# A change to a kernel

A Trainium2 kernel in Tile. Each change is traced through the code before it is run; then its result is given, and at the end why.

## The inputs

From the reference program:

~~~python
D_MODEL = 4096
BATCH = 1
SEQ = 256
DEPTH = 1
CHUNK = 64
N_LEFT_CHUNKS = 8
BAND = N_LEFT_CHUNKS + 1
A_WIDTH = D_MODEL // 2
A_HEAD_DIM = 128
A_HEADS = A_WIDTH // A_HEAD_DIM
REL_MAX = 128
REL_SIZE = REL_MAX + CHUNK
B_WIDTH = D_MODEL - A_WIDTH
POOL_WINDOWS = (2, 4, 8, 16)
B_GROUPS = len(POOL_WINDOWS)
B_GROUP_DIM = B_WIDTH // B_GROUPS
MIX_WIDTH = A_WIDTH + B_WIDTH
IN_COLS = 4 * A_WIDTH + 2 * B_WIDTH
XA_HEADS = 4
XA_HEAD_DIM = D_MODEL // 16
XA_WIDTH = XA_HEADS * XA_HEAD_DIM
N_MEM = 256
EPS = 1e-6
NEG_INF = -1e30
kernel_name = "hybrid_chunked_attn_multiscale_pool_block"
_drawn_inputs = setup_inputs
def setup_inputs(seed: int = 0) -> dict:
    key = jax.random.key(seed)
    ks = jax.random.split(key, 18)
    f32 = jnp.float32
    def nrm(k, shape, scale):
        return jax.random.normal(k, shape, f32) * scale
    def gain(k, shape):
        return 1.0 + 0.05 * jax.random.normal(k, shape, f32)
    return {
        "x": nrm(ks[0], (BATCH, SEQ, D_MODEL), 1.0),
        "mem": nrm(ks[1], (BATCH, N_MEM, D_MODEL), 1.0),
        "g_mix_pre": gain(ks[2], (DEPTH, D_MODEL)),
        "w_in": nrm(ks[3], (DEPTH, D_MODEL, IN_COLS), D_MODEL ** -0.5),
        "rel_bias": nrm(ks[4], (DEPTH, A_HEADS, REL_SIZE), 0.5),
        "w_pool": nrm(ks[5], (DEPTH, B_GROUPS, B_GROUP_DIM, B_GROUP_DIM), B_GROUP_DIM ** -0.5),
        "pool_scale": gain(ks[6], (DEPTH, B_WIDTH)),
        "w_out": nrm(ks[7], (DEPTH, MIX_WIDTH, D_MODEL), MIX_WIDTH ** -0.5),
        "g_mix_post": gain(ks[8], (DEPTH, D_MODEL)),
        "g_xa_pre": gain(ks[9], (DEPTH, D_MODEL)),
        "g_mem": gain(ks[10], (DEPTH, D_MODEL)),
        "w_xq": nrm(ks[11], (DEPTH, D_MODEL, XA_WIDTH), D_MODEL ** -0.5),
        "w_xk": nrm(ks[12], (DEPTH, D_MODEL, XA_WIDTH), D_MODEL ** -0.5),
        "w_xv": nrm(ks[13], (DEPTH, D_MODEL, XA_WIDTH), D_MODEL ** -0.5),
        "w_xo": nrm(ks[14], (DEPTH, XA_WIDTH, D_MODEL), XA_WIDTH ** -0.5),
        "g_xa_post": gain(ks[15], (DEPTH, D_MODEL)),
    }
def setup_inputs(seed=0):
    import zlib
    import numpy as np
    out = dict(_drawn_inputs(seed))
    spreads = {}
    factors = {}
    for name, (base, spread) in spreads.items():
        noise = np.random.default_rng([zlib.crc32(name.encode()), seed]).standard_normal(out[name].shape)
        drawn = base * np.exp(spread * noise) if base else spread * noise
        out[name] = __import__('jax').numpy.asarray(drawn.astype(out[name].dtype))
    for name, factor in factors.items():
        out[name] = (out[name] * factor).astype(out[name].dtype)
    return out
~~~

## The kernel

This version passes the check below. Parts that the changes do not touch are left out, as marked.

~~~python
from contextlib import ExitStack
import numpy as np
import concourse.bass as bass
import concourse.tile as tile
from concourse import mybir
from concourse._compat import with_exitstack
from concourse.masks import make_identity
F32 = mybir.dt.float32
F32R = mybir.dt.float32r
AF = mybir.ActivationFunctionType
OP = mybir.AluOpType
AX = mybir.AxisListType
P = 128
S = 256
D = 4096
KT = D // P
NH = 16
HD = 128
XH = 4
XHD = 256
CHUNK = 64
REL_MAX = 128
EPS = 1e-6
SUB = 1024
WINDOWS = (2, 4, 8, 16)
NEG_INF = -1e30
G_MIX_PRE, G_MIX_POST, G_XA_PRE, G_MEM, G_XA_POST = 0, 32, 64, 96, 128
POOL_SCALE = 160
INV_COUNT = 176
NVEC = INV_COUNT + 4 * 16
XO_HEAD = 6
TAIL = 8
PAIRS = ([p for g in range(4) for p in (("A", g), ("B", g))] + [("U", g) for g in range(4)]
         + [("O", m) for m in range(4)])
DIRECT = (("A", 0), ("O", 0))
FAST = {"in": (2, 4, 6, 8, 10, 12, 14), "out": (2, 4, 6, 8, 10, 12, 14)}
QUADS = KT // 2
POOL_AT = {7: 0, 9: 2}
def stage_of(pair):
    return "first" if pair == ("A", 0) else "out" if pair[0] == "O" else "in"
def fast_quads(pair):
    if pair in DIRECT:
        return ()
    f = FAST[stage_of(pair)]
    return tuple(c for c in f if c > 7) if pair == ("B", 0) else f
def plain_late(pair):
    return pair[0] == "O" or pair == ("B", 0)
def strips(pair):
    kind, j = pair
    a, b = {"A": (32, 48), "B": (0, 16), "U": (64, 80), "O": (0, 4)}[kind]
    w = 8 if kind == "O" else 4
    return [[o + w * j + c for c in range(4)] for o in (a, b)]
def plan():
    def cols(kind, c):
        return [[(kind, c, 8 * s + i) for i in range(8)] for s in range(KT // 8)]
    def strip(kind, g, k):
        return [(kind, g, k), (kind, g, k + 1)]
    def pool(g, c):
        return [[("pool", g, c + j, i) for j in range(2) for i in range(4)]]
    subs, meta = [], []
    def put(new):
        subs.extend(new)
        meta.extend([None] * len(new))
    for i, pair in enumerate(PAIRS):
        kind = "out" if pair[0] == "O" else "in"
        n1, n2 = strips(pair)
        for o in range(QUADS):
            if o in POOL_AT and i and PAIRS[i - 1][0] == "U":
                put(pool(PAIRS[i - 1][1], POOL_AT[o]))
            for half in range(2):
                subs.append([(kind, c, 2 * o + half) for c in n1 + n2])
                meta.append((pair, o, half))
    for k in range(0, KT, 2):
        put([[("xk", k)], [("xk", k + 1)], strip("xv", 0, k)])
# ... lines 75 to 85 left out
def stream_order():
    return plan()[0]
@with_exitstack
def block_kernel(ctx: ExitStack, tc: tile.TileContext, x, mem, ws, relb, vecs, out):
# ... lines 90 to 92 left out
    WB = 5
    RAWB = 4
    MB = 6
    const = ctx.enter_context(tc.tile_pool(name="const", bufs=1))
    wpool = ctx.enter_context(tc.tile_pool(name="wpool", bufs=1))
    com = ctx.enter_context(tc.tile_pool(name="com", bufs=1))
    scratch = ctx.enter_context(tc.tile_pool(name="scratch", bufs=1, space=bass.MemoryType.DRAM))
    psum = ctx.enter_context(tc.tile_pool(name="psum", bufs=1, space=bass.MemoryType.PSUM))
# ... lines 101 to 103 left out
    def bank(name):
        tag = free_banks.pop(0)
        t = psum.tile([P, 512], F32, tag=tag, name=name)
        owner[id(t)] = (tag, t)
        return t
    def done(t):
        free_banks.append(owner.pop(id(t))[0])
    def buf(tag, shape, name, dtype=F32, bufs=1):
        return com.tile(shape, dtype, tag=tag, name=name, bufs=bufs)
    tasks, firsts = {}, {}
    def at(i, f, *a):
        tasks.setdefault(i, []).append((f, a))
    def first_at(i, f, *a):
        firsts.setdefault(i, []).append((f, a))
    def pairs(ap):
        return ap.rearrange("p (a b) -> p a b", b=S)
    def tiles(ap):
        return ap.rearrange("p (a b) -> p a b", b=P)
    def tok(t):
        return slice(t * P, t * P + P)
    V, A, T_ = nc.vector, nc.scalar, nc.tensor
    tt = buf("T", [P, 1536], "tt")
    ev = {k: buf(f"e_{k}", [P, 512], f"e_{k}") for k in ("t", "u2", "u3", "c")}
    raws, Hs, Ls = {}, {}, {}
    held = {}
    def load_sub(s, cuts=1):
        if s < n:
            raws[s] = wpool.tile([P, SUB], F32, tag="raw", name="raw", bufs=RAWB)
            w = SUB // cuts
            for j in range(cuts):
                nc.sync.dma_start(raws[s][:, j * w:j * w + w], ws[s][:, j * w:j * w + w])
    def piece(src, cuts=1, to=None):
        w = src.shape[1]
        if to:
            h, l = to()
        else:
            h = wpool.tile([P, SUB], F32R, tag="wh", name="wh", bufs=WB)[:, :w]
            l = wpool.tile([P, SUB], F32R, tag="wl", name="wl", bufs=WB)[:, :w]
        for j in range(cuts):
            c = slice(j * w // cuts, (j + 1) * w // cuts)
            A.copy(h[:, c], src[:, c])
            V.tensor_sub(l[:, c], src[:, c], h[:, c].bitcast(F32))
        return h, l
    def fast(s):
        m = meta[s]
        return m[1] in fast_quads(m[0])
    def split_sub(s, cuts=1):
        Hs[s], Ls[s] = piece(raws.pop(s), cuts, held.get(s))
        load_sub(s + RAWB)
    def quad_sums(s):
        r1, r2 = raws[s], raws[s + 1]
        V.tensor_sub(tt[:, 0:512], r2[:, 512:], r1[:, 512:])
        V.tensor_sub(r1[:, 512:], r1[:, 512:], r1[:, :512])
    def quad_split(s):
        r1, r2 = raws.pop(s), raws.pop(s + 1)
        w = Hs[s] = {}
        w["b2"] = piece(r2)
        w["b1"] = piece(r1)
        t2 = tt[:, 512:1024]
        V.tensor_sub(t2, r2[:, 512:], r1[:, 512:])
        V.tensor_sub(tt[:, 1024:1536], r2[:, :512], t2)
        load_sub(s + RAWB)
        load_sub(s + RAWB + 1)
    def quad_rest(s):
        Hs[s]["t3"] = piece(tt[:, 0:1024])
        Hs[s]["t4"] = piece(tt[:, 1024:1536])
    jobs = {}
    for s in range(n):
        m = meta[s]
        wide = m and m[0] not in DIRECT
        if wide and fast(s):
            if m[2] == 0:
                for j, f in enumerate((quad_sums, quad_split, quad_rest)):
                    jobs.setdefault(s - 3 + j, []).append((f, (s,)))
        else:
            i = s - (2 if wide and m[1] > fast_quads(m[0])[0] else 3)
            jobs.setdefault(i, []).append((split_sub, (s, 1 if s else 2)))
    def split_act(dst, src, g):
        A.activation(dst[0], src, AF.Copy, scale=g)
        V.scalar_tensor_tensor(dst[1], src, g, dst[0].bitcast(F32), op0=OP.mult, op1=OP.subtract)
    def split_copy(h, l, src):
        A.copy(h, src)
        V.tensor_sub(l, src, h.bitcast(F32))
    class Rms:
        def __init__(self, name, acc, sqs, dg, R):
            self.name, self.acc, self.sqs, self.dg, self.R = name, acc, sqs, dg, R
            self.fresh, self.sq, self.i = True, None, 0
        def square(self, src):
            if self.fresh:
                A.activation(pairs(self.acc), src, AF.Square)
                self.fresh = False
            else:
                self.sq = pairs(self.sqs[self.i % 2])[:, :src.shape[1], :]
                self.i += 1
                A.activation(self.sq, src, AF.Square)
        def add(self):
            if self.sq is not None:
                a = pairs(self.acc)
                V.tensor_add(a, a, self.sq)
                self.sq = None
        def sums(self):
            self.p = bank("ms")
            src = pairs(self.acc)
            for t in range(2):
                for j in range(2):
                    T_.matmul(self.p[:, t:t + 1], src[:, j, tok(t)], ones[:, 0:1], start=t + j == 0, stop=j == 1,
                              skip_group_check=True)
        def root(self, src=None):
            v = const.tile([P, 2], F32, name=f"v_{self.name}")
            V.tensor_scalar(v, self.p[:, 0:2] if src is None else src, 1.0 / D, EPS, op0=OP.mult, op1=OP.add)
            if src is None:
                done(self.p)
            self.r = const.tile([P, 2], F32, name=f"r_{self.name}")
            nc.gpsimd.tensor_tensor(out=self.r, in0=v, in1=half, op=OP.pow)
            if self.dg is not None:
                V.tensor_mul(tiles(self.dg), ident[:, None, :].to_broadcast([P, 2, P]),
                             self.r[:, :, None].to_broadcast([P, 2, P]))
        def spread(self):
            self.q = bank("mr")
            T_.matmul(self.q[:, :S], ones, self.dg, start=True, stop=True)
        def keep(self):
            A.copy(self.R, self.q[:, :S])
            done(self.q)
        def all_at(self, i):
            at(i, self.sums)
            first_at(i + 1, self.root)
            if self.dg is not None:
                at(i + 2, self.spread)
                first_at(i + 3, self.keep)
    def mm_cols(acc, H, L, kk, X, first, last):
        w = slice(kk * P, kk * P + P)
        T_.matmul(acc, H[:, w], X, start=first, stop=last, skip_group_check=True)
        T_.matmul(acc[:, :S], L[:, w], X[:, :S], start=False, stop=last, skip_group_check=True)
    def mm_block(acc, xs, w, first, last):
        T_.matmul(acc, xs[0], w[0], start=first, stop=False)
        T_.matmul(acc, xs[1], w[0], start=False, stop=False)
        T_.matmul(acc, xs[0], w[1], start=False, stop=last)
    def mm_tokens(accs, H, L, w, X, first, last):
        for t in range(2):
            mm_block(accs[t], (X[:, tok(t)], X[:, S + t * P:S + t * P + P]), (H[:, w], L[:, w]), first, last)
    def gather(acc, dst, t):
        A.copy(t, acc[:, S:])
        V.tensor_add(dst, acc[:, :S], t)
        done(acc)
    accs = {}
    where = {}
    slot, first_slot, end_slot = {}, {}, {}
    for i, s in enumerate(subs):
        if meta[i]:
            slot[meta[i]] = i
            first_slot.setdefault(meta[i][0], i)
            end_slot[meta[i][0]] = i + 1
            continue
        for t in s:
            where.setdefault(t[:-1], {})[t[-1]] = i
    def begin(*key):
        return min(where[key].values())
    def end(*key):
        return max(where[key].values())
    HOME = {}
    APART = "in", 14
    for stage, units, homes in (
            ("in", (6, 7), (("Fb1", (0, 1, 3, 5)), ("Fb2", (7, 9)), ("Fa1", (2, 4, 6, 11, 13)),
                            ("Fa2", (8, 10, 12, 15, 14)))),
            ("out", (4, 8), (("Fb1", (0, 1, 2, 4)), ("Fb2", (3, 5, 7)), ("Fa1", (6, 8, 9, 10, 11)),
                             ("Fa2", (12, 13, 14, 15))))):
        for tag, cs in homes:
            o = 0
            for c in cs:
                HOME[stage, c] = tag, o, units[c in FAST[stage] and (stage, c) != APART]
                o += HOME[stage, c][2]
    for c in range(QUADS):
        HOME["first", c] = f"Fa{1 + c // 8}", 4 * (c % 8), 4
    forms = {tag: buf(tag, [P, 256 * u], tag, dtype=F32R)
             for tag, u in (("Fa1", 33), ("Fa2", 33), ("Fb1", 24), ("Fb2", 12))}
    PLACE = {
        "in": ("A12", "A22", "S4", "S1", "S2", "S3", "A11"),
        "out": ("A11", "A21", "A12", "A22", "S4", "S1", "S2", "S3"),
    }
    extra = {}
    def block(stage, c):
        tag, o, u = HOME[stage, c]
        f = forms[tag][:, 256 * o:256 * (o + u)]
        return tiles(f[:, :u * P]), tiles(f[:, u * P:])
    def unit(pair, c, half, name):
        stage = stage_of(pair)
        h, l = block(stage, c)
        if stage != "first" and c in FAST[stage]:
            if name in ("X1", "X2"):
                name = f"A{name[1]}{half + 1}"
            if stage == "in" and (name == "A21" or name == "A11" and (stage, c) == APART):
                return extra[c, name]
            u = PLACE[stage].index(name)
        else:
            u = ("X1", "X2", "D").index(name) + (3 if stage == "in" else 2) * half
        return h[:, u, :], l[:, u, :]
    def sums_of(a11, a21, a12, a22, dst):
        V.tensor_add(dst[:, 1, :], a21, a22)
        V.tensor_sub(dst[:, 2, :], dst[:, 1, :], a11)
        V.tensor_sub(dst[:, 3, :], a11, a21)
        V.tensor_sub(dst[:, 0, :], a12, dst[:, 2, :])
    def products(pair, o, half):
        if pair in DIRECT:
            return (("c11", "X1", 0), ("c21", "X2", 0), ("c12", "X1", 1), ("c22", "X2", 1))
        if o in fast_quads(pair):
            if half == 0:
                return (("P2", "A12", ("b2", 0)), ("P3", "S4", ("b2", 1)), ("P1", "A11", ("b1", 0)),
                        ("P5", "S1", ("b1", 1)))
            return ("P7", "S3", ("t3", 0)), ("P6", "S2", ("t3", 1)), ("P4", "A22", ("t4", 0))
        if plain_late(pair):
            return ("P2", "X1", 0), ("P4", "X2", 0), ("P3", "X1", 1), ("Q", "X2", 1)
        return ("P2", "X1", 0), ("P4", "X2", 0), ("P3", "D", 1), ("P5", "X2", 1)
    left = {}
    for pair in PAIRS:
        for o in range(QUADS):
            for half in range(2):
                for k, _, _ in products(pair, o, half):
                    left[pair, k] = left.get((pair, k), 0) + 1
    open_banks = {}
    def mm_pair(i):
        pair, o, half = meta[i]
        if fast(i):
            w = Hs.pop(i - 1) if half else Hs[i]
        else:
            w = Hs.pop(i), Ls.pop(i)
        for k, xname, wn in products(pair, o, half):
            key = pair, k
            start = key not in open_banks
            if start:
                open_banks[key] = bank(k)
            left[key] -= 1
            if fast(i):
# ... lines 336 to 339 left out
            c = slice(512 * wn, 512 * wn + 512)
            mm_block(open_banks[key], unit(pair, o, half, xname), (h[:, c], l[:, c]), start, left[key] == 0)
    def take(pair, k):
        assert left[pair, k] == 0
        b = open_banks.pop((pair, k))
        done(b)
        return b
    def result(pair):
        names = ("t", "u3", "u2", "c") if plain_late(pair) else ("t", "c", "u2", "u3")
        return dict(zip(("c11", "c21", "c12", "c22"), (ev[k] for k in names)))
    def early(pair):
        t, u2, u3, c = ev["t"], ev["u2"], ev["u3"], ev["c"]
        A.copy(t, take(pair, "P1"))
        V.tensor_add(u2, t, take(pair, "P6"))
        V.tensor_add(u3, u2, take(pair, "P7"))
        if plain_late(pair):
            p5 = take(pair, "P5")
            V.tensor_add(u2, u2, p5)
            V.tensor_add(c, u3, p5)
    def late1(pair):
        r, t, u2, u3, c = result(pair), ev["t"], ev["u2"], ev["u3"], ev["c"]
        if pair in DIRECT:
            for j, k in enumerate(("c11", "c21")):
                A.activation(r[k], take(pair, k), AF.Copy, scale=rx.r[:, j:j + 1] if pair == ("A", 0) else 1.0)
            return
        V.tensor_add(t, t, take(pair, "P2"))
        V.tensor_add(r["c21"], u3, take(pair, "P4"))
    def late2(pair):
        r, t, u2, u3, c = result(pair), ev["t"], ev["u2"], ev["u3"], ev["c"]
        if pair in DIRECT:
            for j, k in enumerate(("c12", "c22")):
                A.activation(r[k], take(pair, k), AF.Copy, scale=rx.r[:, j:j + 1] if pair == ("A", 0) else 1.0)
        elif plain_late(pair):
# ... lines 373 to 379 left out
    def turn(pair, k, dst, scale=1.0):
        src, p = result(pair)[k], bank("tn")
        for c in range(4):
            T_.transpose(p[:, c * P:(c + 1) * P], src[:, c * P:(c + 1) * P], ident)
        if scale == 1.0:
            A.copy(dst, tiles(p))
        else:
            A.activation(dst, tiles(p), AF.Copy, scale=scale)
        done(p)
    def gate(pair, k):
        g, th = result(pair)[k], hd["x7"][:, 512:]
        A.activation(th, g, AF.Tanh, scale=0.5)
        V.scalar_tensor_tensor(g, th, 1.0, g, op0=OP.add, op1=OP.mult)
    for pair in PAIRS:
        if pair not in DIRECT:
            at(slot[pair, fast_quads(pair)[-1], 1] + 1, early, pair)
        e = end_slot[pair]
        at(e, late1, pair)
        at(e + 1, late2, pair)
    xch = {}
    hd = {"x7": buf("X7", [P, 1024], "x7"), "x6": buf("X6", [P, 1024], "x6")}
    rx = Rms("x", ev["t"], (ev["u2"], ev["u3"]), hd["x7"][:, 0:256], hd["x7"][:, 256:512])
    def load_x(c, key, eng=None):
        xch[key, c] = pairs(tt[:, 512 * (c % 3):512 * (c % 3) + 512])
        (eng or nc.sync).dma_start(xch[key, c], x[c])
    def x_prep(c):
        h, l = block("first", c)
        for j in range(2):
            k = 2 * c + j
            split_act((h[:, 2 * j:2 * j + 2, :], l[:, 2 * j:2 * j + 2, :]), tiles(xch[0, c][:, j, :]),
                      gv[:, G_MIX_PRE + k:G_MIX_PRE + k + 1])
    def x_stat(c):
        rx.square(xch.pop((0, c)))
        rx.add()
    rx.all_at(KT // 2 - 1)
    def x_forms(c):
        src = xch.pop((1, c))
        ft = tiles(hd["ft"][c % 2])
        R = tiles(rx.R)
        spots = ((6, 8), (0, 2)) if c in FAST["in"] else ((0, 2), (3, 5))
        for j in range(2):
            k = 2 * c + j
            a, b = spots[j]
            V.scalar_tensor_tensor(ft[:, a:b, :], tiles(src[:, j, :]), gv[:, G_MIX_PRE + k:G_MIX_PRE + k + 1], R,
                                   op0=OP.mult, op1=OP.mult)
        if c in FAST["in"]:
            sums_of(ft[:, 6, :], ft[:, 7, :], ft[:, 0, :], ft[:, 1, :], ft[:, 2:6, :])
        else:
            q = ft[:, :6, :].rearrange("p (k f) b -> p k f b", f=3)
            V.tensor_sub(q[:, :, 2, :], q[:, :, 0, :], q[:, :, 1, :])
    def x_split(c):
        ft = tiles(hd["ft"][c % 2])
        h, l = block("in", c)
        split_copy(h, l, ft[:, :h.shape[1], :])
        if ("in", c) == APART:
            e = hd["x5"][:, 0, 256:512]
            extra[c, "A11"] = e[:, :P], e[:, P:]
            split_copy(*extra[c, "A11"], ft[:, 6, :])
        if c in FAST["in"] and c not in fast_quads(("B", 0)):
            j = FAST["in"].index(c)
            e = hd["extra"][:, 256 * j:256 * j + 256]
            extra[c, "A21"] = e[:, :P], e[:, P:]
            split_copy(*extra[c, "A21"], ft[:, 7, :])
    def x_buffers():
        hd["ft"] = [buf(tag, [P, 1024], "ft") for tag in ("X2", "X3")]
        hd["extra"] = buf("X4", [P, 1024], "extra", dtype=F32R)
        hd["x5"] = buf("X5", [P, 2, 512], "x5", dtype=F32R)
    first = KT // 2 + 3
    at(first - 3, x_buffers)
    for c in range(QUADS):
        i = first + (3 * c) // 2
        at(i - 3, load_x, c, 1)
        first_at(i, x_forms, c)
    for c in range(QUADS):
        first_at(first + (3 * c) // 2 + 1, x_split, c)
    def a_gates(hg):
        gate(("A", hg), "c12")
        gate(("A", hg), "c22")
    def a_keep(hg):
        r = result(("A", hg))
        if hg == 0:
            vs = buf("X0", [P, 1024], "vs", dtype=F32R)
            hd["vs"] = vs[:, :512], vs[:, 512:]
            hd["sg"] = buf("X1", [P, 4, S], "sg")
        split_copy(*hd["vs"], r["c11"])
        A.copy(hd["x6"][:, :512], r["c21"])
    def a_turn(hg, t):
        turn(("A", hg), ("c12", "c22")[t], hd["sg"][:, :, tok(t)], 0.5)
    def b_turn(hg, j):
        if hg == 0:
            hd["qk"[j]] = buf(("X2", "X3")[j], [P, 4, S], "qk"[j])
        for t in range(2):
            turn(("B", hg), f"c{t + 1}{j + 1}", hd["qk"[j]][:, :, tok(t)])
    def head_bias(h):
        nc.sync.dma_start(hd["x6"][:, 512:896], relb[h])
    def head_qk_split(h):
        if "hl" not in hd:
            hd["hl"] = buf("X4", [P, 2, 512], "ahl", dtype=F32R)
            hd["ql"] = hd["x5"][:, 0, :256]
        d, q = hd["hl"], hd["ql"]
        split_copy(d[:, 0, :S], d[:, 0, S:], hd["k"][:, h % 4, :])
        split_copy(q[:, :P], q[:, P:], hd["q"][:, h % 4, P:])
    def mm3(o, w, wl, x, xl, start, stop):
        T_.matmul(o, w, x, start=start, stop=False, skip_group_check=True)
        T_.matmul(o, w, xl, start=False, stop=False, skip_group_check=True)
        T_.matmul(o, wl, x, start=False, stop=stop, skip_group_check=True)
    def head_scores(h):
        p, d, q = bank("sc"), hd["hl"], hd["ql"]
        T_.matmul(p[:, 0:P], hd["q"][:, h % 4, 0:P], hd["k"][:, h % 4, 0:P], start=True, stop=False,
                  skip_group_check=True)
        mm3(p[:, P:384], q[:, :P], q[:, P:], d[:, 0, :S], d[:, 0, S:], False, True)
        hd["s", h] = p
    parts = (slice(0, P), slice(P, 384))
    def head_max(h):
        e, p = hd["x7"][:, :384], hd.pop(("s", h))
        V.scalar_tensor_tensor(e, p[:, :384], HD ** -0.5, hd["x6"][:, 512:896], op0=OP.mult, op1=OP.add)
        done(p)
        st = buf("st", [P, 8], "st", bufs=2)
        for t, c in enumerate(parts):
            V.reduce_max(st[:, t:t + 1], e[:, c], axis=AX.X)
        V.tensor_scalar(st[:, 2:4], st[:, 0:2], -1.0, None, op0=OP.mult)
        hd["p", h] = e, st
    def head_exp(h):
        e, st = hd["p", h]
        for t, c in enumerate(parts):
            A.activation(e[:, c], e[:, c], AF.Exp, bias=st[:, 2 + t:3 + t], accum_out=st[:, 4 + t:5 + t])
    def head_soft(h):
        e, st = hd.pop(("p", h))
        V.reciprocal(st[:, 6:8], st[:, 4:6])
        for t, c in enumerate(parts):
            A.activation(e[:, c], e[:, c], AF.Copy, scale=st[:, 6 + t:7 + t])
        hd["p", h] = e
    def head_turn(h):
        p, e = bank("pt"), hd.pop(("p", h))
        for j in range(3):
            T_.transpose(p[:, j * P:(j + 1) * P], e[:, j * P:(j + 1) * P], ident)
        hd["pt", h] = p
    def head_turned(h):
        p = hd.pop(("pt", h))
        A.copy(hd["x7"][:, 128:512], p[:, :384])
        done(p)
    def head_pt_split(h):
        split_copy(hd["hl"][:, 1, :S], hd["hl"][:, 1, S:], hd["x7"][:, 128:384])
    def head_att(h):
        p, vs, d = bank("at"), hd["vs"], hd["hl"]
        c = slice((h % 4) * P, (h % 4) * P + P)
        mm3(p[:, :S], vs[0][:, c], vs[1][:, c], d[:, 1, :S], d[:, 1, S:], True, False)
        T_.matmul(p[:, P:S], hd["x6"][:, c], hd["x7"][:, 384:512], start=False, stop=True, skip_group_check=True)
        hd["at", h] = p
    yd = scratch.tile([QUADS, P, 2, S], F32, name="yd")
    def head_y(h):
        p = hd.pop(("at", h))
        y = hd["sg"][:, h % 4, :]
        V.tensor_mul(y, p[:, :S], y)
        done(p)
    def y_store(kt, src, j):
        nc.sync.dma_start(yd[kt // 2][:, kt % 2, :], hd[src][:, j, :])
    for hg in range(4):
        e = end_slot["A", hg]
        at(e + (3 if hg else 11), a_gates, hg)
        at(e + (6 if hg else 13), a_keep, hg)
        for t in range(2):
            at(e + (10 if hg else 13) + 2 * t, a_turn, hg, t)
        e = end_slot["B", hg]
        at(e + 2, b_turn, hg, 0)
        at(e + 3, b_turn, hg, 1)
        for j in range(4):
            h, o = 4 * hg + j, e + 6 + 7 * j
            at(o - 3, head_bias, h)
            at(o - 2, head_qk_split, h)
            at(o, head_scores, h)
            first_at(o + 1, head_max, h)
            at(o + 2, head_exp, h)
            first_at(o + 3, head_soft, h)
            at(o + 5, head_turn, h)
            first_at(o + 6, head_turned, h)
            at(o + 6, head_pt_split, h)
            at(o + 9, head_att, h)
            at(o + 10, head_y, h)
            at(o + 12, y_store, h, "sg", j)
    pg = {}
    def pool_u(g):
        if g == 0:
            for k, tag in (("u", "X2"), ("w", "X3")):
                pg[k] = buf(tag, [P, 4, S + 16], k)
                V.memset(pg[k][:, :, 0:16], 0.0)
            pg["d"] = [hd["hl"], None]
        for t in range(2):
            turn(("U", g), f"c{t + 1}1", pg["u"][:, :, 16 + t * P:16 + t * P + P])
    def pool_sum(g, b, j):
        step, o = 1 << j, 2 * (1 - j % 2)
        src = pg["w"][:, o:o + 2, :] if j else pg["u"][:, 2 * b:2 * b + 2, :]
        o = 2 * (j % 2)
        V.tensor_add(pg["w"][:, o:o + 2, 16:], src[:, :, 16:], src[:, :, 16 - step:S + 16 - step])
    def pool_d(g, b):
        u = pg["u"][:, 2 * b:2 * b + 2, :]
        o = 2 * (g % 2)
        w = pg["w"][:, o:o + 2, :]
        f = buf("f", [P, 2, 16], "f")
        ic = gv[:, INV_COUNT + 16 * g:INV_COUNT + 16 * g + 16][:, None, :].to_broadcast([P, 2, 16])
        V.tensor_mul(f, w[:, :, 16:32], ic)
        d = w[:, :, 16:]
        V.scalar_tensor_tensor(d, d, 1.0 / WINDOWS[g], u[:, :, 16:], op0=OP.mult, op1=OP.subtract)
        V.tensor_sub(d[:, :, 0:16], f, u[:, :, 16:32])
        if b and g in (0, 3):
            pg["d"][1] = buf("X5" if g else "X0", [P, 2, 512], "d1", dtype=F32R)
        hl = pg["d"][b]
        A.copy(hl[:, :, :S], d)
    def pool_rest(g, b):
        hl, o = pg["d"][b], 2 * (g % 2)
        V.tensor_sub(hl[:, :, S:], pg["w"][:, o:o + 2, 16:], hl[:, :, :S].bitcast(F32))
    def pool_turn(g, t):
        turn(("U", g), ("c12", "c22")[t], hd["sg"][:, :, tok(t)], 0.5)
    def pool_y(g, c):
        p = accs.pop(("pool", g, c))
        for j in range(2):
            y = hd["sg"][:, c + j, :]
            k = POOL_SCALE + 4 * g + c + j
            V.scalar_tensor_tensor(y, p[:, j * S:j * S + S], gv[:, k:k + 1], y, op0=OP.mult, op1=OP.mult)
        done(p)
    for g in range(4):
        e = end_slot["U", g]
        at(e + 2, pool_u, g)
        for b in range(2):
            i = e + 3 + 4 * b
            for j in range(g + 1):
                at(i + j // 2, pool_sum, g, b, j)
            at(i + 2, pool_d, g, b)
            at(i + 3, pool_rest, g, b)
            at(e + 3 + 2 * b, gate, ("U", g), ("c12", "c22")[b])
# ... lines 610 to 615 left out
    def load_y(c):
        if c < 4 and c % 2 == 0:
            hd["yin", c // 2] = buf(("X0", "X6")[c // 2], [P, 2, 2, S], "yin")
        ych[c] = hd["yin", c % 4 // 2][:, c % 2, :, :]
        nc.sync.dma_start(ych[c], yd[c])
    def y_sums(c):
        u = ych[c].rearrange("p a (t b) -> p (a t) b", b=P)
        ych[c] = [u]
        if c in FAST["out"]:
            t = tiles(tt[:, 512 * (c // 2 % 2):512 * (c // 2 % 2) + 512])
            sums_of(u[:, 0, :], u[:, 1, :], u[:, 2, :], u[:, 3, :], t)
            ych[c].append(t)
    def y_round(c):
        for j, t in enumerate(ych[c]):
            A.copy(block("out", c)[0][:, 4 * j:4 * j + 4, :], t)
    def y_rest(c):
        h, l = block("out", c)
        for j, t in enumerate(ych.pop(c)):
            V.tensor_sub(l[:, 4 * j:4 * j + 4, :], t, h[:, 4 * j:4 * j + 4, :].bitcast(F32))
    for c in range(QUADS):
# ... lines 636 to 641 left out
    ssq = const.tile([P, 2, 8], F32, name="ssq")
    def x2(k, m=1):
        return x2t[k // 4][:, k % 4:k % 4 + m, :]
    def o_turn(m, s):
        if m == 0 and s == 0:
            x2t.extend(buf(f"X{j}", [P, 4, S], f"x2_{j}") for j in range(8))
        for t in range(2):
            turn(("O", m), f"c{t + 1}{s + 1}", x2t[2 * m + s][:, :, tok(t)])
    def o_sq(m, s):
        for t in range(2):
            b = result(("O", m))[f"c{t + 1}{s + 1}"]
            A.activation(b, b, AF.Square, accum_out=ssq[:, t, 2 * m + s:2 * m + s + 1])
# ... lines 654 to 658 left out
    e_out = end_slot["O", 3] - 1
    ry = Rms("y", None, None, tt[:, 768:1024], ev["c"][:, 0:256])
    def y_root():
        s = const.tile([P, 2], F32, name="s_y")
        V.reduce_sum(s, ssq, axis=AX.X)
        ry.root(s)
# ... lines 665 to 668 left out
    def late_buffers():
        lc = late["lc"] = buf("Fb1", [P, 6144], "lc")
        late["k"] = [pairs(lc[:, 1024 * j:1024 * j + 1024]) for j in range(2)]
        late["v"] = [pairs(lc[:, 2048 + 1024 * j:2048 + 1024 * j + 1024]) for j in range(2)]
        late["qe"] = pairs(lc[:, 4096:5120]).rearrange("p (a b) c -> p a (b c)", b=2)
        late["xt"] = [lc[:, 5120 + 512 * j:5120 + 512 * j + 512] for j in range(2)]
        rm.acc, rm.sqs = lc[:, 3072:3584], (lc[:, 3584:4096], lc[:, 4096:4608])
        late["m"] = buf("Fb2", [P, MB, 512], "mhl", dtype=F32R)
    mch, mHL = {}, {}
    rm = Rms("m", None, None, None, None)
    count = [0]
    def load_m(c, j):
        if j and c % 4 > 1:
            mch[c] = pairs(ev[("u2", "u3")[c % 2]])
        else:
            mch[c] = late["v"][j][:, 2 * (c % 2):2 * (c % 2) + 2, :]
        nc.sync.dma_start(mch[c], mem[c])
    def m_prep(kt, stat):
        mHL[kt] = late["m"][:, count[0] % MB, :]
        count[0] += 1
        split_act((mHL[kt][:, :S], mHL[kt][:, S:]), mch[kt // 2][:, kt % 2, :], gv[:, G_MEM + kt:G_MEM + kt + 1])
        if kt % 2:
            c = mch.pop(kt // 2)
            if stat:
                rm.square(c)
    def m_pass(slots, home, stat=False):
        for kt, i, j in slots:
            if kt % 2 == 0:
                at(j, load_m, kt // 2, home)
            at(i, m_prep, kt, stat)
            if stat and kt % 2:
                at(i + 1, rm.add)
    uses = sorted(where["xk",].items())
    at(uses[0][1] - 8, late_buffers)
    m_pass([(k, i - 3, i - 6) for k, i in uses], 0, True)
    rm.all_at(uses[-1][1])
    m_pass([(k, i - 2, i - 6) for k, i in sorted(where["xv", 1].items())], 1)
    kv = {}
    def xk_keep(j):
        a = accs["xk",][j]
        kv["kt"] = late["xt"][j % 2]
        A.activation(kv["kt"], a, AF.Copy, scale=rm.r[:, j // 2:j // 2 + 1])
        done(a)
    def xk_turn(j):
        t, s = divmod(j, 2)
        p = bank("kp")
        for c in range(4):
            T_.transpose(p[:, c * P:(c + 1) * P], kv["kt"][:, c * P:(c + 1) * P], ident)
        A.copy(late["k"][s][:, :, tok(t)], tiles(p))
        done(p)
    def xv_keep(s):
        for t, a in enumerate(accs.pop(("xv", s))):
            A.activation(late["v"][s][:, 2 * t:2 * t + 2, :], pairs(a), AF.Copy, scale=rm.r[:, t:t + 1])
            done(a)
# ... lines 723 to 729 left out
    def h2HL(k):
        return h2[k // 16][:, k % 16, :]
    def load_x2(c):
        t = late["k"][c // 2 % 2]
        for j in range(2):
            x2c[c + j] = t[:, 2 * j:2 * j + 2, :]
            nc.sync.dma_start(x2c[c + j], x[c + j])
    def x2_sum(c):
        if c == 0:
            for j in range(2):
                h2[j] = buf(f"Fa{j + 1}", [P, 16, 512], "h2HL", dtype=F32R)
        for k in (2 * c, 2 * c + 1):
            V.scalar_tensor_tensor(x2(k)[:, 0, :], x2(k)[:, 0, :], gv[:, G_MIX_POST + k:G_MIX_POST + k + 1], ry.R,
                                   op0=OP.mult, op1=OP.mult)
        V.tensor_add(x2(2 * c, 2), x2(2 * c, 2), x2c.pop(c))
    def x2_split(c):
        r2.square(x2(2 * c, 2))
        for k in (2 * c, 2 * c + 1):
            split_act((h2HL(k)[:, :S], h2HL(k)[:, S:]), x2(k)[:, 0, :], gv[:, G_XA_PRE + k:G_XA_PRE + k + 1])
        r2.add()
# ... lines 750 to 759 left out
    def scaled(key, dst, R):
        s = tt[:, 512:768]
        gather(accs.pop(key), s, tt[:, 0:256])
        V.tensor_mul(dst, s, R.R)
    def xq_keep(c):
        scaled(("xq", c), late["qe"][:, 0, (c % 2) * S:(c % 2) * S + S], r2)
    sc = XHD ** -0.5
    def xa_scores(h):
        p, q, k = bank("xs"), pairs(late["qe"][:, 0, :]), late["k"][h // 2]
        for i in range(2):
            for j in range(2):
                T_.matmul(p[:, i * S:(i + 1) * S], q[:, j, i * P:(i + 1) * P], k[:, 2 * (h % 2) + j, :],
                          start=j == 0, stop=j == 1)
        xa["s", h] = p
    def xa_max(h):
        xa["st"] = buf("st", [P, 8], "xst", bufs=2)
        V.reduce_max(xa["st"][:, 0:2], pairs(xa["s", h]), axis=AX.X)
        V.tensor_scalar(xa["st"][:, 2:4], xa["st"][:, 0:2], -sc, None, op0=OP.mult)
    def xa_exp(h):
        p, e, st = xa.pop(("s", h)), pairs(late["qe"][:, 1, :]), xa["st"]
        for i in range(2):
            A.activation(e[:, i, :], p[:, i * S:(i + 1) * S], AF.Exp, bias=st[:, 2 + i:3 + i], scale=sc,
                         accum_out=st[:, 4 + i:5 + i])
        done(p)
        xa["e", h] = e, st
    def xa_soft(h):
        e, st = xa.pop(("e", h))
        V.reciprocal(st[:, 6:8], st[:, 4:6])
        for i in range(2):
            V.tensor_scalar(e[:, i, :], e[:, i, :], st[:, 6 + i:7 + i], None, op0=OP.mult)
        xa["p", h] = e
    def xa_turn(h):
        p, e = bank("xt"), xa.pop(("p", h))
        for j in range(2):
            for i in range(2):
                T_.transpose(p[:, j * S + i * P:j * S + (i + 1) * P], e[:, i, j * P:(j + 1) * P], ident)
        xa["pt", h] = p
    def xa_turned(h):
        t, p = pairs(late["xt"][h % 2]), xa.pop(("pt", h))
        A.copy(t, pairs(p))
        done(p)
        xa["pt", h] = t
    def xa_att(h):
        p, t = bank("xat"), xa.pop(("pt", h))
        for d in range(2):
            for j in range(2):
                v = late["v"][h // 2][:, 2 * j + h % 2, d * P:(d + 1) * P]
                T_.matmul(p[:, d * S:(d + 1) * S], v, t[:, j, :], start=j == 0, stop=j == 1)
        xa["at", h] = p
    def xa_out(h):
        if h == 0:
            xa["o"] = buf("Fa2", [P, 16, 512], "xoHL", dtype=F32R)
        a = xa.pop(("at", h))
        p, o = pairs(a), xa["o"][:, 2 * h:2 * h + 2, :]
        A.copy(o[:, :, :S], p)
        V.tensor_sub(o[:, :, S:], p, o[:, :, :S].bitcast(F32))
        done(a)
# ... lines 817 to 836 left out
    for h in (2, 3):
        at(e + 2, xa_att, h)
        first_at(e + 3, xa_out, h)
    rz = Rms("z", tt[:, 1024:1536], (ev["u2"], ev["u3"]), None, None)
    y2 = {}
    def xo_keep(c):
        if c == 0:
            y2["y"] = buf("Fa1", [P, KT, S], "y2")
        gather(accs.pop(("xo", c)), y2["y"][:, c, :], tt[:, 256 * (c % 2):256 * (c % 2) + 256])
    def xo_sq(c):
        rz.square(y2["y"][:, c:c + 2, :])
    def xo_add(c):
        rz.add()
        for k in (c, c + 1):
            V.tensor_scalar(y2["y"][:, k, :], y2["y"][:, k, :], gv[:, G_XA_POST + k:G_XA_POST + k + 1], None,
                            op0=OP.mult)
    first_tail = KT - TAIL
# ... lines 854 to 859 left out
    def hold_upper(j):
        r = xa["o"][:, 8 + 4 * j:12 + 4 * j, :].rearrange("p a b -> p (a b)")
        return r[:, :SUB], r[:, SUB:]
    def hold_forms():
        r = buf("Fb2", [P, 2, SUB], "wtail", dtype=F32R)
        return r[:, 0, :], r[:, 1, :]
    for j in range(2):
# ... lines 867 to 869 left out
    zs = const.tile([P, 2, 2], F32, name="zs")
    def tail_base():
        rz.sums()
        z["base"] = const.tile([P, 2], F32, name="z_base")
        V.tensor_scalar(z["base"], rz.p[:, 0:2], 1.0 / D, EPS, op0=OP.mult, op1=OP.add)
        done(rz.p)
    def tail_stat(t, j):
        A.activation(ev["u2"], accs["xo", j, t] if t and j else ev["tc"[j]], AF.Square, accum_out=zs[:, t, j:j + 1])
        b = z["b"] = z["base"][:, t:t + 1] if j == 0 else z["b"]
        v = const.tile([P, 1], F32, name=f"v_z{t}{j}")
        V.tensor_scalar(v, zs[:, t, j:j + 1], 1.0 / D, b, op0=OP.mult, op1=OP.add)
        z["b"] = v
    def tail_root(t):
        r = z["r", t] = const.tile([P, 1], F32, name=f"r_z{t}")
        nc.gpsimd.tensor_tensor(out=r, in0=z["b"], in1=half[:, 0:1], op=OP.pow)
        V.tensor_scalar(tt[:, 768:896], ident, r[:, 0:1], None, op0=OP.mult)
    def tail_spread(t):
        z["q", t] = bank("mr")
        T_.matmul(z["q", t][:, :P], ones, tt[:, 768:896], start=True, stop=True)
    def tail_copy(t, j):
        a = accs.pop(("xo", j, t))
        A.copy(ev["tc"[j]], a)
        done(a)
    def tail_turn(t, j):
        p = z["p", j] = bank("tn")
        for c in range(4):
            T_.transpose(p[:, c * P:(c + 1) * P], ev["tc"[j]][:, c * P:(c + 1) * P], ident)
    def tail_gain(t, j):
        p = z.pop(("p", j))
        for c in range(4):
            k = first_tail + 4 * j + c
            V.tensor_scalar(y2["y"][:, k, tok(t)], p[:, c * P:(c + 1) * P], gv[:, G_XA_POST + k:G_XA_POST + k + 1],
                            None, op0=OP.mult)
        done(p)
    def tail_scale(t, a, b):
        y = y2["y"][:, a:b, tok(t)]
        V.tensor_mul(y, y, z["q", t][:, :P][:, None, :].to_broadcast([P, b - a, P]))
        if b == (first_tail if t else KT):
            done(z["q", t])
    def tail_out(t, eng, a, b):
        y = y2["y"][:, a:b, tok(t)]
        eng.tensor_add(y, y, x2(a, b - a)[:, :, tok(t)])
        (nc.scalar if t and eng is nc.gpsimd else nc.sync).dma_start(out[:, a:b, tok(t)], y)
    def tail_last(j):
        a, e = accs.pop(("xo", j, 1), None), ev["tc"[j]]
        A.activation(e, e if a is None else a, AF.Copy, scale=z["r", 1])
        if a is not None:
            done(a)
    def tail_end(j):
        p = z.pop(("p", j))
        a = first_tail + 4 * j
        for c in range(4):
            V.scalar_tensor_tensor(y2["y"][:, a + c, tok(1)], p[:, c * P:(c + 1) * P],
                                   gv[:, G_XA_POST + a + c:G_XA_POST + a + c + 1], x2(a + c)[:, 0, tok(1)],
                                   op0=OP.mult, op1=OP.add)
        done(p)
        nc.sync.dma_start(out[:, a:a + 4, tok(1)], y2["y"][:, a:a + 4, tok(1)])
# ... lines 927 to 962 left out
    def mm_tail(i):
        t = int(i >= n)
        s = i - t * TAIL
        j, k = divmod(s - (n - TAIL), TAIL // 2)
        if k == 0:
            accs["xo", j, t] = bank("xo")
        for kk in range(2):
            X, w = xa["o"][:, 2 * k + kk, :], slice(512 * kk, 512 * kk + 512)
            mm_block(accs["xo", j, t], (X[:, tok(t)], X[:, S + t * P:S + t * P + P]), (Hs[s][:, w], Ls[s][:, w]),
                     k + kk == 0, k == TAIL // 2 - 1 and kk == 1)
    def mm_pool(key, H, L, kk, kt):
        c = key[2]
        if c % 2 == 0 and kt == 0:
            accs[key] = bank("pool")
        acc = accs["pool", key[1], c - c % 2][:, S * (c % 2):S * (c % 2) + S]
        X, w = pg["d"][kt // 2][:, kt % 2, :], slice(kk * P, kk * P + P)
        for j, (a, b) in enumerate(((H, X[:, :S]), (H, X[:, S:]), (L, X[:, :S]))):
            T_.matmul(acc, a[:, w], b, start=kt + j == 0, stop=kt == 3 and j == 2, skip_group_check=True)
    def mm(i):
# ... lines 982 to 985 left out
        H, L = Hs.pop(i), Ls.pop(i)
        for kk, t in enumerate(subs[i]):
# ... lines 988 to 999 left out
            else:
                if kind == "xq":
                    X = h2HL(kt)
                else:
                    X = xa["o"][:, kt, :]
                mm_cols(accs[key], H, L, kk, X, first, last)
    gv = const.tile([P, NVEC], F32, name="gv")
# ... lines 1007 to 1013 left out
    ident = const.tile([P, P], F32, name="ident")
    make_identity(nc, ident)
    ones = const.tile([P, P], F32, name="ones")
    V.memset(ones, 1.0)
    half = const.tile([P, 2], F32, name="half")
    V.memset(half, -0.5)
    A.activation(const.tile([P, 2], F32, name="warm"), half, AF.Exp)
# ... lines 1021 to 1044 left out
    def cols(a):
        return np.ascontiguousarray(a.reshape(a.shape[0] // P, P, -1))
# ... lines 1047 to 1051 left out
    tiles = {"in": w_in, "out": w_out, "xq": w_xq, "xo": w_xo}
# ... lines 1053 to 1070 left out
def bias_tiles(rel_bias):
    def tile_of(q0, nk):
        q, k = q0 + np.arange(P)[:, None], np.arange(nk)[None, :]
        b = rel_bias[0][:, np.clip(q - k, -(CHUNK - 1), REL_MAX) + CHUNK - 1]
        return np.where((k // CHUNK <= q // CHUNK)[None], b, np.float32(NEG_INF))
    return np.ascontiguousarray(np.concatenate([tile_of(0, P), tile_of(P, S)], axis=2).astype(np.float32))
def kernel(**inputs):
# ... lines 1078 to 1080 left out
    def tokens(a):
        t = a[0].T.reshape(KT // 2, 2, P, S)
        return np.ascontiguousarray(t.transpose(0, 2, 1, 3))
# ... lines 1084 to 1098 left out
    args = [nc.dram_tensor(k, a.shape, mybir.dt.from_np(a.dtype), kind="ExternalInput").ap() for k, a in arrays.items()]
    args.append(nc.dram_tensor("out_dram", (P, KT, S), F32, kind="ExternalOutput").ap())
# ... lines 1101 to 1106 left out
~~~

## The check

Each version is built for the chip and then run in the instruction-level simulator with its race detector on. The run must end, and the outputs must be finite and agree with the reference within bounds. A version can fail by a data race, a semaphore race, a deadlock, NaN or inf, wrong values, a read of memory that it has not written, or a refusal by the build. The simulator fills memory that was never written with NaN and refuses most reads of bytes that still belong to an earlier tile. Tile gives a tile its slot at its first write; tiles of one tag take their slots in the order in which the code first writes them, while other ready work may be reordered; a deadlock over slots is found when the kernel is built.

## Change 1, to the kernel above

~~~diff
--- before.py
+++ after.py
@@ -42,7 +42,11 @@
     if pair in DIRECT:
         return ()
     f = FAST[stage_of(pair)]
-    return tuple(c for c in f if c > 7) if pair == ("B", 0) else f
+    if pair == ("B", 0):
+        return tuple(c for c in f if c > 7)
+    if pair in (("U", 1), ("U", 2), ("U", 3)):
+        return tuple(c for c in f if c != 6)
+    return f
 def plain_late(pair):
     return pair[0] == "O" or pair == ("B", 0)
 def strips(pair):
@@ -262,6 +266,8 @@
         return max(where[key].values())
     HOME = {}
     APART = "in", 14
+    EXTRA = {(2, "A21"): ("X4", 0), (4, "A21"): ("X4", 1), (6, "A21"): ("X5", 0), (6, "D1"): ("X5", 1),
+             (14, "A11"): ("X5", 2)}
     for stage, units, homes in (
             ("in", (6, 7), (("Fb1", (0, 1, 3, 5)), ("Fb2", (7, 9)), ("Fa1", (2, 4, 6, 11, 13)),
                             ("Fa2", (8, 10, 12, 15, 14)))),
@@ -291,7 +297,9 @@
         if stage != "first" and c in FAST[stage]:
             if name in ("X1", "X2"):
                 name = f"A{name[1]}{half + 1}"
-            if stage == "in" and (name == "A21" or name == "A11" and (stage, c) == APART):
+            if name == "D":
+                name = ("S3", "D1")[half]
+            if stage == "in" and (c, name) in extra:
                 return extra[c, name]
             u = PLACE[stage].index(name)
         else:
@@ -431,19 +439,18 @@
         ft = tiles(hd["ft"][c % 2])
         h, l = block("in", c)
         split_copy(h, l, ft[:, :h.shape[1], :])
-        if ("in", c) == APART:
-            e = hd["x5"][:, 0, 256:512]
-            extra[c, "A11"] = e[:, :P], e[:, P:]
-            split_copy(*extra[c, "A11"], ft[:, 6, :])
-        if c in FAST["in"] and c not in fast_quads(("B", 0)):
-            j = FAST["in"].index(c)
-            e = hd["extra"][:, 256 * j:256 * j + 256]
-            extra[c, "A21"] = e[:, :P], e[:, P:]
-            split_copy(*extra[c, "A21"], ft[:, 7, :])
+        for k, (name, u) in enumerate((("A21", 7), ("A11", 6), ("D1", 2))):
+            if (c, name) in EXTRA:
+                tag, o = EXTRA[c, name]
+                e = hd[tag][:, 256 * o:256 * o + 256]
+                extra[c, name] = e[:, :P], e[:, P:]
+                if name == "D1":
+                    V.tensor_sub(ft[:, u, :], ft[:, 0, :], ft[:, 1, :])
+                split_copy(*extra[c, name], ft[:, u, :])
     def x_buffers():
         hd["ft"] = [buf(tag, [P, 1024], "ft") for tag in ("X2", "X3")]
-        hd["extra"] = buf("X4", [P, 1024], "extra", dtype=F32R)
-        hd["x5"] = buf("X5", [P, 2, 512], "x5", dtype=F32R)
+        for tag in ("X4", "X5"):
+            hd[tag] = buf(tag, [P, 1024], f"extra{tag[1]}", dtype=F32R)
     first = KT // 2 + 3
     at(first - 3, x_buffers)
     for c in range(QUADS):
@@ -458,11 +465,10 @@
     def a_keep(hg):
         r = result(("A", hg))
         if hg == 0:
-            vs = buf("X0", [P, 1024], "vs", dtype=F32R)
-            hd["vs"] = vs[:, :512], vs[:, 512:]
+            hd["v"] = buf("X0", [P, 1024], "v")[:, :512], hd["x6"][:, :512]
             hd["sg"] = buf("X1", [P, 4, S], "sg")
-        split_copy(*hd["vs"], r["c11"])
-        A.copy(hd["x6"][:, :512], r["c21"])
+        for t in range(2):
+            A.copy(hd["v"][t], r[f"c{t + 1}1"])
     def a_turn(hg, t):
         turn(("A", hg), ("c12", "c22")[t], hd["sg"][:, :, tok(t)], 0.5)
     def b_turn(hg, j):
@@ -472,22 +478,10 @@
             turn(("B", hg), f"c{t + 1}{j + 1}", hd["qk"[j]][:, :, tok(t)])
     def head_bias(h):
         nc.sync.dma_start(hd["x6"][:, 512:896], relb[h])
-    def head_qk_split(h):
-        if "hl" not in hd:
-            hd["hl"] = buf("X4", [P, 2, 512], "ahl", dtype=F32R)
-            hd["ql"] = hd["x5"][:, 0, :256]
-        d, q = hd["hl"], hd["ql"]
-        split_copy(d[:, 0, :S], d[:, 0, S:], hd["k"][:, h % 4, :])
-        split_copy(q[:, :P], q[:, P:], hd["q"][:, h % 4, P:])
-    def mm3(o, w, wl, x, xl, start, stop):
-        T_.matmul(o, w, x, start=start, stop=False, skip_group_check=True)
-        T_.matmul(o, w, xl, start=False, stop=False, skip_group_check=True)
-        T_.matmul(o, wl, x, start=False, stop=stop, skip_group_check=True)
     def head_scores(h):
-        p, d, q = bank("sc"), hd["hl"], hd["ql"]
-        T_.matmul(p[:, 0:P], hd["q"][:, h % 4, 0:P], hd["k"][:, h % 4, 0:P], start=True, stop=False,
-                  skip_group_check=True)
-        mm3(p[:, P:384], q[:, :P], q[:, P:], d[:, 0, :S], d[:, 0, S:], False, True)
+        p, q, k = bank("sc"), hd["q"][:, h % 4, :], hd["k"][:, h % 4, :]
+        T_.matmul(p[:, 0:P], q[:, 0:P], k[:, 0:P], start=True, stop=False, skip_group_check=True)
+        T_.matmul(p[:, P:384], q[:, P:], k, start=False, stop=True, skip_group_check=True)
         hd["s", h] = p
     parts = (slice(0, P), slice(P, 384))
     def head_max(h):
@@ -516,15 +510,15 @@
         hd["pt", h] = p
     def head_turned(h):
         p = hd.pop(("pt", h))
-        A.copy(hd["x7"][:, 128:512], p[:, :384])
+        if h == 0:
+            hd["t"] = buf("X4", [P, 1024], "ptc")[:, :384]
+        A.copy(hd["t"], p[:, :384])
         done(p)
-    def head_pt_split(h):
-        split_copy(hd["hl"][:, 1, :S], hd["hl"][:, 1, S:], hd["x7"][:, 128:384])
     def head_att(h):
-        p, vs, d = bank("at"), hd["vs"], hd["hl"]
+        p, v, t = bank("at"), hd["v"], hd["t"]
         c = slice((h % 4) * P, (h % 4) * P + P)
-        mm3(p[:, :S], vs[0][:, c], vs[1][:, c], d[:, 1, :S], d[:, 1, S:], True, False)
-        T_.matmul(p[:, P:S], hd["x6"][:, c], hd["x7"][:, 384:512], start=False, stop=True, skip_group_check=True)
+        T_.matmul(p[:, :S], v[0][:, c], t[:, :S], start=True, stop=False, skip_group_check=True)
+        T_.matmul(p[:, P:S], v[1][:, c], t[:, S:], start=False, stop=True, skip_group_check=True)
         hd["at", h] = p
     yd = scratch.tile([QUADS, P, 2, S], F32, name="yd")
     def head_y(h):
@@ -546,14 +540,12 @@
         for j in range(4):
             h, o = 4 * hg + j, e + 6 + 7 * j
             at(o - 3, head_bias, h)
-            at(o - 2, head_qk_split, h)
             at(o, head_scores, h)
             first_at(o + 1, head_max, h)
             at(o + 2, head_exp, h)
             first_at(o + 3, head_soft, h)
             at(o + 5, head_turn, h)
             first_at(o + 6, head_turned, h)
-            at(o + 6, head_pt_split, h)
             at(o + 9, head_att, h)
             at(o + 10, head_y, h)
             at(o + 12, y_store, h, "sg", j)
@@ -563,7 +555,7 @@
             for k, tag in (("u", "X2"), ("w", "X3")):
                 pg[k] = buf(tag, [P, 4, S + 16], k)
                 V.memset(pg[k][:, :, 0:16], 0.0)
-            pg["d"] = [hd["hl"], None]
+            pg["d"] = [None, None]
         for t in range(2):
             turn(("U", g), f"c{t + 1}1", pg["u"][:, :, 16 + t * P:16 + t * P + P])
     def pool_sum(g, b, j):
@@ -581,8 +573,8 @@
         d = w[:, :, 16:]
         V.scalar_tensor_tensor(d, d, 1.0 / WINDOWS[g], u[:, :, 16:], op0=OP.mult, op1=OP.subtract)
         V.tensor_sub(d[:, :, 0:16], f, u[:, :, 16:32])
-        if b and g in (0, 3):
-            pg["d"][1] = buf("X5" if g else "X0", [P, 2, 512], "d1", dtype=F32R)
+        if g == 0 or b and g == 3:
+            pg["d"][b] = buf("X5" if g else ("X4", "X0")[b], [P, 2, 512], f"d{b}", dtype=F32R)
         hl = pg["d"][b]
         A.copy(hl[:, :, :S], d)
     def pool_rest(g, b):
~~~

### Trace

1. The diff in order.
 - `fast_quads`: U1, U2, U3 drop quad 6.
 - `EXTRA`: a table of 256-column spots in tags X4 and X5.
 - `unit`: "D" becomes S3 or D1, and the lookup is by `(c, name) in extra`.
 - `x_split`: writes the extras from the table, with the new D1. `x_buffers`: X4 and X5 become flat [P,1024] F32R tiles.
 - `a_keep`: V is kept as F32 in X0 and X6.
 - `head_qk_split`, `mm3`, `head_pt_split`: removed. Scores and attention use F32 matmuls.
 - `head_turned`: writes a new X4 tile, "ptc".
 - `pool_u`, `pool_d`: "d0" is allocated on X4 and "d1" on X0 at g = 0, and X5 is used at g = 3, b = 1.

2. Algebra of plain quad 6 in U1..U3. `products` gives P2:X1·B0, P4:X2·B0, P3:D·B1, P5:X2·B1. D must be X1−X2 for each half. For half 0 it is S3. `sums_of` is called with dst = `ft[:, 2:6]`, so dst[3] = a11−a21 sits in ft 5, and PLACE "in" has S3 at index 5. Correct. For half 1, `V.tensor_sub(ft[:, u, :], ft[:, 0, :], ft[:, 1, :])` with u = 2 gives a12−a22, since `spots` (6,8),(0,2) put A12 and A22 at ft 0 and 1. Correct. X1 resolves to A11 (index 6) and A12 (index 0). X2 resolves to A21 (extra) and A22 (index 1). Quad 6 has 7 units, so index 6 exists.

3. Does D1 destroy S4? ft 2 holds S4. `split_copy(h, l, ft[:, :h.shape[1], :])` reads it before the loop in code order, and Tile tracks the later write as a WAR on the same tile. The next filler of ft[0] is `x_forms(8)` at first+12, after `x_split(6)` at first+10. Closed.

4. Are all extras written, under the looked-up names, before use? B0 is plain on quads 2, 4, 6 and asks for A21 there: all three are in the table. Quad 14 has 6 units (APART), and its A11 goes to X5 columns 512:768, taken from ft 6. Quads 8, 10, 12 never ask for A21, because they are fast in every "in" pair. With first = 19, `x_split(6)` runs at slot 29 and B0 quad 6 at slot 44. `x_split(14)` runs at 41 and its first read is at slot 60. Could "D" reach a missing entry? A "D" on a quad of FAST["in"] arises only for quad 6 of U1..U3; B0 is `plain_late` and uses no D, and neither do the O pairs. Closed.

5. Counts and banks. `left` is built from `products`, so it follows the change. P1, P6, P7 now come from six quads, the last still 14, so `early` finds zero left. P2..P5 open at quads 0 and 1 as before, and P1, P6, P7 at quad 2. Seven banks open at the same slots, so the eighth bank's users see no change.

6. Weight jobs around quad 6 in U1..U3. Let the pool sub before quad 7 be s. Quad 6 is s−2 and s−1, with 6 > 2, so its splits run at s−4 and s−3. The pool sub (meta None) splits at s−3. Is s split before s−1? `jobs` is filled in order of s, so s−1 comes first. Quad 7 splits at s−1 and s, and quad 8's `quad_sums(s+3)` at s comes after. raws[s+4] was loaded by split_sub(s). Loads stay in sequence: splitting s−2 loads s+2, s−1 loads s+3, s loads s+4, within RAWB = 4. Pieces: at slot s−3 the live ones are s−3, s−2, s−1, s, four against WB = 5. At slot s−6 the fast quad 4 has b2, b1, t3, t4 plus s−4, five. At s−5 a sixth needs b2, which the matmuls of slot s−6 release. No cycle. The body of `mm_pair` is partly left out, but its non-fast branch takes `Hs.pop(i), Ls.pop(i)`, which `split_sub` fills.

7. Host stream: `plan` appends the same subs whatever `fast_quads` says. `weight_stream` is left out; the printed code takes raw B1|B2 for both paths.

8. Scores. q and k are [P,4,S] F32 tiles in X2 and X3. The first matmul, start=True, writes p[:, 0:128]. The second, start=False, writes p[:, 128:384]. The Trainium skill (PSUM) says `first_mm` clears the bits of the whole bank, so the second overwrites there: tile 1 queries against 256 keys. Correct, with F32 operands on both sides and 256 output columns, within a bank.

9. Attention. `head_turn` lays out keys0×q0, keys0×q1, keys1×q1, 384 columns. `t[:, :S]` meets v[0] (c11, tokens 0..127) into p[:, :256]. `t[:, S:]` is 128 columns, meets v[1] (c21) and adds into p[:, 128:256], whose bits were set by the first. Correct, and plain F32 in place of the three-part product loses no precision.

10. Lifetimes of V and t. Does `a_keep(hg)` overwrite V too early? It runs at e_B(hg−1)+38, and the last attention of the previous group is at +36. `head_bias` writes X6 512:896, apart from V's 0:512. `head_turned(h+1)` comes at o+13, against `head_att(h)` at o+9. Softmax stays in X7 0:384, and t is no longer there.

11. Slot X4: extra4, ptc, d0, x2_4. extra4 holds only A21 of quads 2 and 4, read only in B0. ptc is first written at e_B0+12, after that. ptc is last read by `head_att(15)` at e_B3+36. U0 is 32 subs with no pool sub, so e_U0 = e_B3+32, and `pool_d(0,0)` at e_U0+5 is e_B3+37. This is one slot later, in code order, so d0 waits on a release that is already issued. No stale read, no cycle.

12. Slots X5 and X0. extra5 is now read through U3 (D1 and A21 of quad 6, A11 of quad 14). Its successor is `pool_d(3,1)` at e_U3+9, past U3. X0: V is last read at e_B3+36, and d1 is first written at e_U0+9 = e_B3+41. `g == 0 or b and g == 3` gives d0 on X4, d1 on X0 at g = 0, and replaces entry 1 with X5 at g = 3, so both entries exist before `hl = pg["d"][b]`.

13. Removed names: "hl", "ql", "vs", "x5" and "extra" as hd keys have no remaining printed reader. Tile sizes per tag are unchanged, so space does not grow. The extras are written as F32R by copy and subtract. V, t, q and k are F32 on both sides of their matmuls, so no mixed pair arises.

14. Forecast: nothing fails in the printed lines. The riskiest new access is the d0 write over ptc in X4, closed by `at(o + 9, head_att, h)` one slot ahead of `at(i + 2, pool_d, g, b)`. The next is D1 in quad 6, closed by the split before the subtraction. A pass is expected.

Verdict before the run: it passes the check (chance of passing: 90 in 100).

### Result

The version passed the check. It also gave the right result on a Trainium2 chip.

## Why change 1 passed

A near version deadlocked:

~~~text
DeadlockException: Deadlock detected!
Tile raw_6897 (needed by I-6898, InstDMACopy from kernel.py::138) is waiting for a slot of tag 'raw' (without tag= or offset=, a tile's tag is its name) of pool 'wpool' (bufs=4); all of that tag's slots are held by raw_6782, raw_6784, raw_6841, raw_6863.
Tile d0_6872 (needed by I-6873, InstTensorCopy from kernel.py::579) is waiting for a slot of tag 'X4' of pool 'com' (bufs=1); all of that tag's slots are held by extra4_559.
If the tiles on a line above must be live at the same time, raise bufs= for their tag or give some of them another tag.
  line 1093, in kernel: with tile.TileContext(nc) as tc:
~~~

From that version to this one:

~~~diff
--- before.py
+++ after.py
@@ -300,5 +300,5 @@
             if name == "D":
                 name = ("S3", "D1")[half]
-            if (c, name) in extra:
+            if stage == "in" and (c, name) in extra:
                 return extra[c, name]
             u = PLACE[stage].index(name)
@@ -512,5 +512,5 @@
         p = hd.pop(("pt", h))
         if h == 0:
-            hd["t"] = hd["x7"][:, 512:896]
+            hd["t"] = buf("X4", [P, 1024], "ptc")[:, :384]
         A.copy(hd["t"], p[:, :384])
         done(p)
~~~

The easiest break is tag X4, whose one slot passes from `extra4` to `ptc`, then to `d0`. That works only if no one reads `extra4` after B0. O0 is DIRECT, so `products` gives it "X1" and "X2" on every quad. On quads 2 and 4, half 0, `unit` renames "X2" to "A21", and both (2, "A21") and (4, "A21") are keys of `extra`, in X4. `if stage == "in" and (c, name) in extra:` sends O0 on to `PLACE["out"]` and its own forms.

The near version tested only `(c, name) in extra`. O0 would then read `extra4` after U3, while `pool_d(0, 0)` needs X4 for `d0` five slots after U0 ends. Hence "Tile d0_6872 ... all of that tag's slots are held by extra4_559". The full `raw` tag is likely the weight stream halted behind that copy. The old line guarded only its `APART` term by quad but kept `stage == "in"` over both names, which protected it before.

The deciding rule comes from the message and the code: a one-slot tag passes on only after its holder's last reader. Without the deadlock, O0 would also have multiplied input forms in place of `yd` forms; not run. The second differing hunk does not remove the deadlock: with the first line unchanged, `ptc` on X4 would wait for `extra4` too. By the code it mends another fault, also not run: `t` in X7 512:896 is written by `head_turned` at e_B+33 for the last head of a group and read by `head_att` at e_B+36, while `gate` for the next pair writes `hd["x7"][:, 512:]` at e_B+35.

The trace in hindsight. The forecast was right. Steps 11 and 12 decided it, with the slot orders +36 before +37 and +36 before +41, which recount correctly. Step 1 is incomplete: it says "the lookup is by `(c, name) in extra`", but the printed line also keeps `stage == "in" and`. Step 5 is false: "P2..P5 open at quads 0 and 1"; all four open at quad 0, half 0. Step 11's "read only in B0" holds only through the stage test, which it never quotes; step 4 clears the O pairs of "D" but not of "A21" or "A11". Steps 6 and 7 touch left-out code in `mm_pair` and `weight_stream`; the pass leaves no failure there.

To carry over. When a lookup of side-stored operands is made general, check every stage that shares the key's quad number and name, including DIRECT pairs whose "X2" is renamed, and compare its last read with the tag's next tile.
